# A change to a kernel

A Trainium2 kernel in raw Bass. Each change is traced through the code before it is run; then its result is given, and at the end why.

## The inputs

From the reference program:

~~~python
D_MODEL = 1024
BATCH = 1
SEQ = 256
DEPTH = 1
HEAD_DIM = 64
A_HEADS = 8
B_HEADS = 8
IDX_HEADS = 8
IDX_DIM = 64
DILATED_PATTERNS = ((128, 1), (512, 4), (2048, 16))
TOPK_MAX = 256
D_A = A_HEADS * HEAD_DIM
D_B = B_HEADS * HEAD_DIM
D_FF = ((8 * D_MODEL + 767) // 768) * 256
ROPE_THETA = 10000.0
RMS_EPS = 1e-6
BLOCK = 128
ATTN_SCALE = HEAD_DIM ** -0.5
IDX_SCALE = (IDX_DIM ** -0.5) * (IDX_HEADS ** -0.5)
IN_SPLITS = (D_A, D_A, D_A, D_B, HEAD_DIM, HEAD_DIM, IDX_HEADS * IDX_DIM, IDX_DIM, IDX_HEADS, D_MODEL, D_MODEL)
IN_OFFSETS = tuple(int(o) for o in np.cumsum(IN_SPLITS)[:-1])
D_IN = int(sum(IN_SPLITS))
MIX_WIDTH = D_MODEL
N_HEADS = (MIX_WIDTH // 2) // HEAD_DIM
N_KV_HEADS = 2
ATTN_WIDTH = N_HEADS * HEAD_DIM
KV_WIDTH = N_KV_HEADS * HEAD_DIM
CONV_CH = MIX_WIDTH - ATTN_WIDTH
CONV_GROUPS = CONV_CH // HEAD_DIM
CONV_W = 31
IN_WIDTH = ATTN_WIDTH + 2 * KV_WIDTH + 2 * CONV_CH
Q_BLOCK = 128
GRID_W = 64
ROPE_AXIS_DIM = HEAD_DIM // 2
def setup_inputs(seed=0):
    out = dict(first_inputs(seed))
    for name, value in second_inputs(seed + 1).items():
        if name != "x":
            out[name + "_2"] = value
    return out
def setup_inputs(seed=0):
    import zlib
    import numpy as np
    out = dict(_drawn_inputs(seed))
    spreads = {}
    factors = {'norm1_g_2': 3.384,
     'q_norm_g_2': 8.0,
     'k_norm_g_2': 8.0,
     'conv_b_2': 15.24,
     'conv_ln_g_2': 13.416,
     'conv_ln_b_2': 24.819,
     'norm2_g_2': 10.3,
     'final_g_2': 8.218}
    for name, (base, spread) in spreads.items():
        noise = np.random.default_rng([zlib.crc32(name.encode()), seed]).standard_normal(out[name].shape)
        drawn = base * np.exp(spread * noise) if base else spread * noise
        out[name] = __import__('jax').numpy.asarray(drawn.astype(out[name].dtype))
    for name, factor in factors.items():
        out[name] = (out[name] * factor).astype(out[name].dtype)
    return out
~~~

## The kernel

This version passes the check below. Parts that the changes do not touch are left out, as marked.

~~~python
from contextlib import ExitStack
import numpy as np
import concourse.bass as bass
from concourse import mybir
F32 = mybir.dt.float32
F32R = mybir.dt.float32r
U32 = mybir.dt.uint32
ALU = mybir.AluOpType
ACT = mybir.ActivationFunctionType
AX_X = mybir.AxisListType.X
P = 128
T = 256
TT = T // P
D = 1024
KD = D // P
HD = 64
NH = 8
FF = 2816
KF = FF // P
TOPK = 64
TAPS = 31
PAD = (TAPS - 1) // 2
POOL_TAPS = 17
PE_TAPS = 28
# ... lines 25 to 31 stand in the diff
NGATE = 2 * KD
CC = 4
EPS = 1e-6
NNORM = 6
TURNED = (0, 1, 3, 4)
SCALE = HD ** -0.5
IDX_SCALE = (HD ** -0.5) * (NH ** -0.5)
MASKED = -1e30
TAKEN = -3e38
GRAIN = 2048
POOL_CUTS = 4
RING = 3
GRANULES = (["qi0", "qi1", "small", "qb0", "qb1", "qa0", "qa1", "ka0", "ka1", "va0", "va1"]
# ... lines 45 to 52 left out
def slot_source(n):
# ... lines 54 to 57 left out
    i, first = int(i), n - int(i)
    if WIDE[kind]:
        return first + 2 * (i % 2), i // 2
    return first + 2 * (i // 2), i % 2
# ... lines 62 to 74 left out
C_ID, C_COS, C_SIN, C_ACOS, C_ASIN = 0, 128, 256, 384, 512
C_MEAN, C_IOTA, C_LOGC, C_CAUSAL = 640, 768, 784, 784 + 512
NCONST = 784 + 1024
G_NORM, G_QK, G_TAP, G_CONV, G_KEYS = 0, 32, 160, 160 + CC * TAPS, 160 + CC * TAPS + 3 * CC
NPARAM = G_KEYS + 2 * NKEY
def constants():
    c = np.zeros((P, NCONST), np.float32)
    c[:, C_ID:C_ID + P] = np.eye(P)
    half = HD // 2
# ... lines 84 to 86 left out
    for t in range(TT):
# ... lines 88 to 98 left out
        count = ((dist >= 0) & (dist <= P)).astype(np.int64)
        for dilation in (4, 16):
            count += (dist >= 0) & (dist % dilation == 0)
        c[:, C_LOGC + t * T:C_LOGC + (t + 1) * T] = np.where(count > 0, np.log(np.maximum(count, 1)), MASKED)
# ... lines 103 to 114 left out
    def plan(self, pool, name, bank=None):
# ... lines 116 to 121 left out
    def bank(self, name):
        return self.banks[self.at[name][0]]
# ... lines 124 to 138 left out
    def empty(self, ins, name, uses=1):
# ... lines 140 to 170 left out
        for half in range(2):
# ... lines 172 to 219 left out
    for half in range(2):
# ... lines 221 to 228 left out
        for half in range(2):
# ... lines 230 to 232 left out
        for half in range(2):
# ... lines 234 to 268 left out
        for half in range(2):
            ps.plan(None, ("mix", t, half), bank=(0, 1, 2, 5)[t * 2 + half])
def kernel_body(nc, x_in, stream, consts_in, params_in, norm_final, norm2_g, final_g,
                           peer_u, peer_v, out):
    with ExitStack() as ctx:
        def sb(name, shape, dt=F32):
            return ctx.enter_context(nc.sbuf_tensor(name, shape, dt))
        def sem(name):
            return ctx.enter_context(nc.semaphore(name))
# ... lines 278 to 324 left out
        u_rows = [at(f"u_row{i}", col, [P, D]) for i, col in enumerate(u_cols)]
        v_rows = [at(f"v_row{i}", col, [P, D]) for i, col in enumerate(v_cols)]
        assert RING == 3 and len(set(u_cols + v_cols)) == 4 * BATCHES
        assert r0 + 2048 + 128 + 256 <= x0
        X = at("residual", x0, [P, TT, D])
# ... lines 330 to 332 left out
        diag = at("diag", x0 + 2 * D, [P, ETOP, P])
# ... lines 334 to 337 left out
        hn = at("hn", x0 + 8 * D, [P, TT, D])
# ... lines 339 to 354 left out
        hot = full[:, 0, :].rearrange("p (w a b) -> p w a b", w=2, b=ETOP)
# ... lines 356 to 363 left out
        root = sb("root", [P, 2 * NNORM])
        rstd = sb("rstd", [P, 2 * NNORM])
# ... lines 366 to 378 left out
        s_top = sb("s_top", [P, 2, ETOP])
        s_idx = sb("s_idx", [P, 3, 2, ETOP], U32)
        c_top = sb("c_top", [P, 3, ETOP])
        c_best = at("c_best", c0 + 11 * ETOP, [P, ETOP])
        c_pos = sb("c_pos", [P, ETOP], U32)
        c_digit = sb("c_digit", [P, 2, ETOP], U32)
        c_part = sb("c_part", [P, 2, ETOP])
        expert = sb("expert", [P, 3, ETOP], U32)
        expert_v = at("expert_of_v", c0 + 8 * ETOP, [P, 3, ETOP], U32)
        c_scalars = sb("c_scalars", [P, 3, 3, 1])
        c_neg, c_sum, c_rs = (c_scalars[:, i] for i in range(3))
        c_exp = at("c_exp", c0, [P, 3, ETOP])
        dots = at("dots", c0 + 3 * ETOP, [P, 3, ETOP])
        gelu = at("gelu", c0 + 6 * ETOP, [P, ETOP])
        mixw = at("mixw", c0 + 7 * ETOP, [P, ETOP])
        ident = consts[:, C_ID:C_ID + P]
        mean_w = consts[:, C_MEAN:C_MEAN + P]
        iota = consts[:, C_IOTA:C_IOTA + 16]
        final_gain = consts[:, C_LOGC:C_LOGC + D]
# ... lines 398 to 408 left out
        ps = Psum(banks, filled, emptied)
# ... lines 410 to 419 left out
        final_done = sem("final_gain_in")
        merged_sum = sem("merged_sum")
        merged_high = sem("merged_high")
        root_done = sem("root_done")
# ... lines 424 to 442 left out
        dve_step = sem("dve_step")
# ... lines 444 to 459 left out
        best_expert = sem("best_expert")
        low_read = sem("low_part_of_wp0_read")
        first_experts = sem("first_half_of_experts")
        rstd_done = sem("token_rstd_done")
        u_free = sem("u_batches_free")
        v_free = sem("v_batches_free")
        u_in = [sem(f"u_in{m}") for m in range(BATCHES)]
        v_in = [sem(f"v_in{m}") for m in range(BATCHES)]
        experts_ready = sem("experts_ready")
        v_named = sem("experts_of_v_named")
# ... lines 470 to 478 stand in the diff
            return params[:, G_TAP + c * TAPS + tap:G_TAP + c * TAPS + tap + 1]
        def first_tap(eng, acc, c):
            return eng.tensor_scalar(acc, conv_in[:, c, 0:T], tap_weight(0, c),
                                     params[:, G_CONV + c:G_CONV + c + 1], ALU.mult, ALU.add)
        def next_tap(eng, out_ap, acc, tap, c):
            return eng.scalar_tensor_tensor(out_ap, conv_in[:, c, tap:tap + T], tap_weight(tap, c), acc, ALU.mult, ALU.add)
        def rows_of(rows, m):
            return rows[2 * m:2 * m + 2]
        def was_read(eng, n):
            name = GRANULES[n]
# ... lines 489 to 494 left out
        def _(sp):
            def load(n):
                r, source = n % RING, slot_source(n)
                if source is None:
                    sp.dma_start(raw[r][:, :], stream[n]).then_inc(weight_in[r], 16)
                    return
                first, half = source
                sp.dma_start(raw[r][:, :].rearrange("p (g n) -> p g n", g=2),
                             stream[first:first + 2, :, half * D:(half + 1) * D].rearrange("g p n -> p g n")).then_inc(weight_in[r], 16)
            sp.dma_start(X[:, 0, :], x_in[0:P, :]).then_inc(x_in_done[0], 16)
            sp.dma_start(consts[:, 0:P], consts_in[:, 0:P]).then_inc(ident_done, 16)
            sp.dma_start(X[:, 1, :], x_in[P:2 * P, :]).then_inc(x_in_done[1], 16)
            load(0)
            sp.dma_start(params[:, :], params_in).then_inc(consts_done, 16)
            load(1)
            sp.dma_start(consts[:, P:], consts_in[:, P:]).then_inc(tables_done, 16)
            load(2)
            def load_query(h):
                sp.dma_start(query_w[h][:, :], stream[NSPLIT + h]).then_inc(
                    weight_in[(NSPLIT + h) % RING] if h < RING else late_weight_in[h - RING], 16)
            for n in range(RING, NSPLIT):
                sp.wait_ge(split_done, n - RING + 1)
                load(n)
                if GRANULES[n] == "wp2":
                    ps.full(sp, ("conv", 3))
                    load_query(5)
            for h in range(RING):
                sp.wait_ge(split_done, NSPLIT + h - RING + 1)
                load_query(h)
            sp.wait_ge(conv_out, 2)
            for h in (6, 7):
                load_query(h)
            sp.wait_ge(low_read, 1)
# ... lines 528 to 538 stand in the diff
            mm = nc.tensor.matmul
            parts_read = [0]
            def mm3(out_ap, left, right, first, last, resumed=False):
                mm(out_ap, left[0], right[0], start=first, stop=False, skip_group_check=resumed)
                mm(out_ap, left[0], right[1], start=False, stop=False, skip_group_check=resumed)
                return mm(out_ap, left[1], right[0], start=False, stop=last, skip_group_check=resumed)
            def high_part(name):
                pe.wait_ge(high_done, GRANULES.index(name) + 1)
            def low_part(name):
                if name == LOW_ON_DVE:
# ... lines 549 to 565 left out
            everything = slice(None)
            def keep_warm(n, bank=y_bank):
                for _ in range(n):
                    mm(bank[:, 0:P], ident, ident, start=True, stop=True)
            def normed_turn(i):
                begin, between, end = BRIDGE[i]
                keep_warm(begin)
                for t, half in norm_pieces(i):
# ... lines 574 to 578 left out
                    for c in range(4):
                        k = 4 * half + c
                        ins = nc.tensor.transpose(bank[:, c * P:(c + 1) * P], xs[:, t, k * P:(k + 1) * P], ident)
# ... lines 582 to 591 left out
            def by_parts(name, ws, source, chunks, outs, shaped, first, last):
                def high_products(t):
                    if first:
                        ps.start(pe, outs[t])
                    out = shaped(outs[t])
                    for k, w in zip(chunks, ws[0]):
                        for x in source:
                            mm(out, x[:, k, t * P:(t + 1) * P], w, start=first and k == chunks[0] and x is source[0], stop=False)
                def low_products(t):
                    out = shaped(outs[t])
                    for k, w in zip(chunks, ws[1]):
                        ins = mm(out, source[0][:, k, t * P:(t + 1) * P], w, start=False, stop=last and k == chunks[-1])
# ... lines 604 to 609 left out
            def wide(name, source, outs, half, first, last):
# ... lines 611 to 613 left out
                return by_parts(name, ws, source, range(4 * half, 4 * half + 4), outs, shaped, first, last)
# ... lines 615 to 634 left out
            def channels(bank, c, w, col, source, chunks, first=0, beside=False):
                for k in chunks:
                    ins = mm3(bank[:, c * T:(c + 1) * T], cut(w, everything, k - first, slice(col, col + P)),
                              cut(source, everything, k), k == first and not beside, k == chunks[-1],
                              beside or chunks[0] > first)
# ... lines 640 to 647 left out
            def turn(source, name, n):
                bank = ps.start(pe, name)
                for c in range(n):
                    ins = nc.tensor.transpose(bank[:, c * P:(c + 1) * P], source(c), ident)
                ps.fill(ins, name)
            def turn_queries(name, b, count, tiles=range(TT)):
                for t in tiles:
                    pe.wait_ge(rotated_done, count + t)
# ... lines 656 to 836 left out
            def out_products(q, t, *parts):
                n, first, last = GRANULES.index(f"wp{q}"), q // 2 == 0, q // 2 == 1
                w_parts = [w[parts_slot(n)][:, :].rearrange("p (g k n) -> p k g n", g=2, k=4) for w in (w_hi, w_lo)]
                acc = ps.bank(("out2", t, q % 2))[:, :].rearrange("p (g n) -> p g n", g=2)
                for part in parts:
                    w = w_parts[part == "low weights"]
                    y = yT_lo if part == "low tokens" else yT_hi
                    for k in range(4):
                        ins = mm(acc, y[:, 4 * (q // 2) + k, t * P:(t + 1) * P], w[:, k], start=first and part == "high" and k == 0,
# ... lines 846 to 852 left out
            def turn_of_out(t, half):
# ... lines 854 to 856 left out
                for c in range(4):
                    k = 4 * half + c
                    ins = nc.tensor.transpose(bank[:, c * P:(c + 1) * P], X[:, t, k * P:(k + 1) * P], ident)
# ... lines 860 to 866 left out
            def query_of_tile(h, t, fresh=False, between=None):
# ... lines 868 to 870 left out
                for half in range(2):
                    if fresh:
                        ps.copied(pe, ("norm", 3, t, half))
                    for c in range(2):
                        if between and half == 0 and c == 1:
                            between()
                        for k in range(4 * half, 4 * half + 4):
                            ins = mm(bank[:, c * P:(c + 1) * P], w[:, k, c * P:(c + 1) * P], hT_whole[:, k, t * P:(t + 1) * P],
                                     start=c == 0 and k == 0, stop=k == KD - 1, skip_group_check=True)
                ps.fill(ins, name)
            def query_of_head(h):
                w = query_weights(h)
                bank = ps.start(pe, ("query", h))
                for c in range(2):
                    for k in range(KD):
                        ins = mm(bank[:, c * T:(c + 1) * T], w[:, k, c * P:(c + 1) * P], hT_whole[:, k, :], start=k == 0, stop=k == KD - 1)
                ps.fill(ins, ("query", h))
            def score_tile(bank, h, t, at):
                for i in range(2):
                    ins = mm(bank[:, at + i * NKEY:at + (i + 1) * NKEY], query[:, h % 2, i, t * P:(t + 1) * P], keysT[:, i, :],
# ... lines 891 to 939 left out
                        tile_scores(1, 1, freed=(match_done, 1))
                    else:
                        head_scores(m)
            def add_rows(accs, m, rows):
                for i, row in enumerate(rows):
                    for half in range(2):
                        ins = mm(accs[half][:, :], diag[:, 2 * m + i, :], row[:, half * 512:(half + 1) * 512],
                                 start=False, stop=True, skip_group_check=True)
                return ins
            for t in range(TT):
# ... lines 950 to 975 stand in the diff
            steps = [0]
            def settle(ins):
                steps[0] += 1
                ins.then_inc(act_step, 1)
                act.wait_ge(act_step, steps[0])
            warmed = [0]
            def warm(function):
                activation(spare[:, warmed[0]:warmed[0] + 1], consts[:, C_IOTA + 1:C_IOTA + 2], function)
                warmed[0] += 1
            def column(buf, n):
                return buf[:, n:n + 1]
            def square(source, t, half, n):
                settle(activation(full[:, 2 * t + half, :], source, ACT.Square, accum_out=sumsq[:, half, n:n + 1]))
            def first_part(n):
                settle(activation(column(var, n), sumsq[:, 0, n:n + 1], ACT.Copy, scale=1.0 / D, bias=EPS))
            def root_of_sums(n):
                activation(column(root, n), sumsq[:, 1, n:n + 1], ACT.Sqrt, scale=1.0 / D,
                           bias=column(var, n)).then_inc(root_done, 1)
            def norm_sums(i, name=None, halves=range(2)):
# ... lines 995 to 999 left out
                for t, half in [x for x in halves_in_order(name) if x[1] in halves]:
# ... lines 1001 to 1005 left out
                    square(X[:, t, half * 512:(half + 1) * 512], t, half, n)
                    if half == 0:
                        first_part(n)
                        continue
                    root_of_sums(n)
                if i == 0:
                    prepare("qi0", 0)
            def both_sums():
                warm(ACT.Sqrt)
                for t, half in halves_in_order("down"):
                    first, second = TT * 2 + t, TT * 3 + t
                    cols = slice(half * 512, (half + 1) * 512)
# ... lines 1018 to 1020 left out
                    square(X[:, t, cols], t, half, first)
                    if half == 0:
                        first_part(first)
                        settle(activation(column(var, second), sumsq[:, 0, first:first + 1], ACT.Copy, scale=EPS / D, bias=EPS * EPS))
                    else:
                        settle(activation(column(var, second), sumsq[:, 1, first:first + 1], ACT.Identity, scale=EPS / D,
                                          bias=column(var, second)))
                    act.wait_ge(gained, 2 * t + half + 1)
                    square(hn[:, t, cols], t, half, second)
                    if half == 0:
                        settle(activation(column(var, second), sumsq[:, 0, second:second + 1], ACT.Identity, scale=1.0 / D,
                                          bias=column(var, second)))
                    else:
                        root_of_sums(second)
                        root_of_sums(first)
            prepared = [0]
            def prepare(name, ahead=RING - 1):
                while prepared[0] <= min(GRANULES.index(name) + ahead, NSPLIT - 1):
# ... lines 1039 to 1045 left out
                    activation(w_hi[parts_slot(n)][:, :], raw[n % RING][:, :], ACT.Copy).then_inc(high_done, 1)
                    prepared[0] += 1
            def high_of_norm(i, halves=range(2)):
                for piece, (t, half) in enumerate(norm_pieces(i)):
# ... lines 1050 to 1052 left out
                    activation(hT_hi[:, 4 * half:4 * half + 4, t * P:(t + 1) * P],
                               ps.bank(("norm", i, t, half))[:, :].rearrange("p (c t) -> p c t", c=4), ACT.Copy).then_inc(ht_high, 1)
            def high_of_y(kind, base, t):
                bank = ps.full(act, ("y", kind, t))
                activation(yT_hi[:, base:base + 4, t * P:(t + 1) * P], bank[:, :].rearrange("p (c t) -> p c t", c=4),
                           ACT.Copy).then_inc(y_high, 1)
            def copy_turned(name, out_ap, scale=1.0):
                bank = ps.full(act, name)
                ps.empty(activation(out_ap, bank[:, :].rearrange("p (c t) -> p c t", c=4), ACT.Copy, scale=scale), name)
# ... lines 1062 to 1066 left out
            def attention(kind, index, base):
                todo = units(kind)
                for s in range(len(todo) + 1):
# ... lines 1070 to 1089 left out
                    if f is not None:
                        prepare(f"gate{f}")
                        bank = ps.full(act, ("gate", f))
                        ps.empty(activation(gates[:, 2 * f:2 * f + 2, :], bank[:, :].rearrange("p (c t) -> p c t", c=2),
                                            ACT.Copy), ("gate", f))
# ... lines 1095 to 1149 left out
            for c in range(KD):
                act.wait_ge(merged_sum, c + 1)
                activation(merged_hi[:, c, :], ps.bank(("up", c))[:, 0:T], ACT.Copy).then_inc(merged_high, 1)
# ... lines 1153 to 1158 left out
            def high_of_ff(j):
                act.wait_ge(ff_full, j + 1)
                activation(ff_hi[:, 2 * j:2 * j + 2, :], full[:, j % 4, :].rearrange("p (c t) -> p c t", c=2),
                           ACT.Copy).then_inc(ff_high, 1)
# ... lines 1163 to 1181 left out
            for n in range(2 * TT):
                t = n % TT
                name, cols = (("kv2", t), 2 * HD) if n < TT else (("q2", t), NH * HD)
# ... lines 1185 to 1188 left out
                activation(relu[:, n % 2, 0:cols], bank[:, 0:cols], ACT.Square).then_inc(head_sq_done, 1)
# ... lines 1190 to 1194 left out
                nh = cols // HD
# ... lines 1196 to 1198 left out
            ps.empty(activation(kT[:, :, :].rearrange("p w t -> p (w t)"), ps.full(act, name)[:, :], ACT.Copy), name)
# ... lines 1200 to 1205 left out
            for t in range(TT):
                mine = slice(t * P, (t + 1) * P)
# ... lines 1208 to 1210 left out
            for t in range(TT):
                mine = slice(t * P, (t + 1) * P)
                act.wait_ge(lnorm_done, t + 1)
                for c in range(CC):
                    ins = activation(conv_b[:, c, mine], conv_a[:, c, mine], ACT.Silu,
                                     bias=params[:, G_CONV + 2 * CC + c:G_CONV + 2 * CC + c + 1],
                                     scale=params[:, G_CONV + CC + c:G_CONV + CC + c + 1])
                settle(ins)
                activation(yT_hi[:, CC:2 * CC, mine], conv_b[:, :, mine], ACT.Copy).then_inc(conv_high, 1)
            act.dma_start(gain3, norm2_g).then_inc(gain2_done, 16)
            act.dma_start(final_gain, final_g).then_inc(final_done, 16)
            def sums_of_tile(t):
                n = TT * 4 + t
                for half in range(2):
                    ps.copied(act, ("out2", t, half))
                    square(X[:, t, half * 512:(half + 1) * 512], t, half, n)
                    if half == 0:
                        first_part(n)
                root_of_sums(n)
            def copy_query_tile(h, t):
                bank = ps.full(act, ("query", h, t))
                ps.empty(activation(query[:, h, :, t * P:(t + 1) * P], bank[:, 0:2 * P].rearrange("p (w t) -> p w t", w=2), ACT.Copy),
                         ("query", h, t))
            def copy_match_tile(h, t):
                bank = ps.full(act, ("match", h, t))
                act.wait_ge(rstd_done, t + 1)
                activation(match[:, t * NH + h, :], bank[:, 0:2 * NKEY], ACT.Copy, scale=column(rstd, TT * 4 + t)).then_inc(match_done, 1)
            def copy_query(h):
                bank = ps.full(act, ("query", h))
                ps.full(act, ("match", h - 2) if h > 3 else ("match", h - 2, 1))
                ps.empty(activation(query[:, h % 2, :, :], bank[:, :].rearrange("p (w t) -> p w t", w=2), ACT.Copy), ("query", h))
            def copy_match(h):
                bank = ps.full(act, ("match", h))
                for t in range(TT):
                    ins = activation(match[:, t * NH + h, :], bank[:, t * 2 * NKEY:(t + 1) * 2 * NKEY], ACT.Copy,
                                     scale=column(rstd, TT * 4 + t))
                ins.then_inc(match_done, 1 if h < NH - 1 else 1 + TT * NH)
            def expert_exp_and_gelu(g, b, first=False):
                act.wait_ge(experts_ready, g + 1)
                activation(c_exp[:, b, :], c_top[:, b, :], ACT.Exp, bias=c_neg[:, b, :], scale=column(rstd, TT * 4) if first else 1.0,
                           accum_out=c_sum[:, b, :]).then_inc(cexp_done, 1)
                act.wait_ge(u_free, g * BATCHES + 2 * BATCHES)
                activation(gelu[:, :], dots[:, b, :], ACT.Gelu_apprx_tanh).then_inc(gelu_done, 1)
            def diagonals(g, first=False):
                act.wait_ge(mixw_done, g + 1)
                for q in range(4):
                    if not first:
                        act.wait_ge(v_free, (g - 1) * BATCHES + (2 * q + 2))
                    for i in range(4 * q, 4 * q + 4):
                        ins = activation(diag[:, i, :], ident, ACT.Copy, scale=mixw[:, i:i + 1])
                    ins.then_inc(diag_done, 1)
# ... lines 1262 to 1271 left out
            for h in range(2, NH):
                copy_query(h)
                for m in scored_after(h):
                    if m == 1:
                        copy_match_tile(1, 1)
                    else:
                        copy_match(m)
                if h == 3:
                    expert_exp_and_gelu(0, 0, first=True)
                if h == 5:
                    diagonals(0, first=True)
            with act.Fori(1, TT * NH, 3) as g0:
                for i in range(3):
# ... lines 1285 to 1297 stand in the diff
            steps = [0]
            loop_step = dve.alloc_register("dve_loop_step")
            in_loop = [False]
            def step(ins):
                steps[0] += 1
                ins.then_inc(dve_step, 1)
            def step_done():
                if in_loop[0]:
                    dve.wait_ge(dve_step, loop_step)
                    dve.reg_add(loop_step, loop_step, 1)
                else:
                    dve.wait_ge(dve_step, steps[0])
            def settle(ins):
                step(ins)
                step_done()
            def column(buf, n):
                return buf[:, n:n + 1]
# ... lines 1315 to 1318 left out
            def norm_scale(n, done):
                dve.wait_ge(root_done, done)
                settle(v.reciprocal(column(rstd, n), column(root, n)))
            def scaled_tokens(t, source, n):
                for half in range(2):
                    cols = slice(half * 512, (half + 1) * 512)
                    v.tensor_scalar(xs[:, t, cols], source[:, t, cols], column(rstd, n), None, ALU.mult).then_inc(normed, 1)
            def norm(i):
                for t in range(TT):
                    n = TT * TURNED[i] + t
                    norm_scale(n, n + 1)
                    scaled_tokens(t, X, n)
# ... lines 1331 to 1344 left out
            def low_of_norm(i, half, t):
                name = ("norm", i, t, half)
                where = (slice(None), slice(4 * half, 4 * half + 4), slice(t * P, (t + 1) * P))
# ... lines 1348 to 1350 left out
            def residual(name, then=None, parts=None):
                for t, half in parts or halves_in_order(name):
                    bank = ps.full(dve, (name, t, half))
                    part = X[:, t, half * 512:(half + 1) * 512]
                    ps.empty(v.tensor_tensor(part, part, bank[:, :], ALU.add), (name, t, half))
                    if then:
                        ps.copied(dve, (name, t, half))
                        then(t, slice(half * 512, (half + 1) * 512))
            def rope(source, heads, t, out_ap):
# ... lines 1360 to 1366 left out
                if out_ap.shape == (P, n):
                    return v.tensor_tensor(out_ap, source, b, ALU.add)
                return v.tensor_tensor(out_ap, row(source, 2, n), row(b, 2, n), ALU.add)
# ... lines 1370 to 1394 left out
            def index_sum(n):
# ... lines 1396 to 1398 left out
                for i, h in enumerate(heads):
# ... lines 1400 to 1402 left out
                    else:
                        ins = v.scalar_tensor_tensor(score[:, t, 0:nk], part, wi[:, t, h:h + 1], score[:, t, 0:nk],
                                                     ALU.mult, ALU.add)
# ... lines 1406 to 1414 left out
            for t in range(TT):
                nk = (t + 1) * P
                settle(v.scalar_tensor_tensor(score[:, t, 0:nk], score[:, t, 0:nk], IDX_SCALE, table(C_CAUSAL, t, T)[:, 0:nk],
                                              ALU.mult, ALU.add))
# ... lines 1419 to 1432 left out
            def acc(c):
# ... lines 1434 to 1499 left out
            def conv_end():
# ... lines 1501 to 1503 left out
                v.tensor_tensor(conv_a[:, 2, :], conv_a[:, 2, :], conv_p[:, :], ALU.add).then_inc(parts_added, 1)
# ... lines 1505 to 1536 left out
            for c in range(KD):
# ... lines 1538 to 1543 left out
                v.tensor_tensor(bank[:, 0:T], bank[:, 0:T], other, ALU.add).then_inc(merged_sum, 1)
# ... lines 1545 to 1564 left out
            for t in range(TT):
                for w in range(2):
# ... lines 1567 to 1569 left out
                    last = v.tensor_tensor(four(turn_tab[:, t, 2 * w + 1, :]), four(table(C_ASIN, t)),
# ... lines 1571 to 1577 left out
            for i in range(4):
                cols = slice(i * 512, (i + 1) * 512)
# ... lines 1580 to 1582 left out
            def down_tile(t):
                residual("down", parts=[(t, 0), (t, 1)],
                         then=lambda t, cols: v.tensor_tensor(hn[:, t, cols], X[:, t, cols], gain2[:, cols], ALU.mult).then_inc(gained, 1))
# ... lines 1586 to 1598 left out
            dve.wait_ge(root_done, TT * 4)
# ... lines 1600 to 1603 left out
            def head_norm(n, bank, heads):
# ... lines 1605 to 1607 left out
                v.tensor_scalar(head_var[:, b, 0:heads], head_ss[:, b, 0:heads], 1.0 / HD, EPS, ALU.mult, ALU.add).then_inc(head_var_done, 1)
# ... lines 1609 to 1634 left out
            for t in range(TT):
# ... lines 1636 to 1644 left out
                v.tensor_tensor(rotated[:, 0, t, 0:2 * P].rearrange("p (h s w) -> p h s w", h=2, s=2), pair(a), pair(b),
                                ALU.add).then_inc(rotated_done, 1)
# ... lines 1647 to 1649 left out
            for t in range(TT):
# ... lines 1651 to 1655 left out
                v.tensor_tensor(rotated[:, 1, t, :], rotated[:, 1, t, :], tmp[:, 1, :], ALU.add).then_inc(rotated_done, 1)
# ... lines 1657 to 1687 left out
            def token_rstd(t):
                n = TT * 4 + t
                dve.wait_ge(root_done, n + 1)
                v.reciprocal(column(rstd, n), column(root, n)).then_inc(rstd_done, 1)
# ... lines 1692 to 1695 left out
            square = lambda ap: ap.rearrange("p (a b) -> p a b", a=ETOP)
# ... lines 1697 to 1699 left out
            def experts_of(cols, nth, ready):
# ... lines 1701 to 1709 left out
                v.scalar_tensor_tensor(expert[:, 0, cols], c_part[:, 0, cols], float(NKEY), c_part[:, 1, cols], ALU.mult,
                                       ALU.add).then_inc(ready, 1)
            def choose_eight():
# ... lines 1713 to 1719 left out
                v.scalar_tensor_tensor(expert[:, 0, 0:1], s_idx[:, 0, 0, 0:1], float(NKEY), s_idx[:, 0, 1, 0:1], ALU.mult,
                                       ALU.add).then_inc(best_expert, 1)
# ... lines 1722 to 1761 left out
            def best_experts(k, b):
# ... lines 1763 to 1765 left out
                if k == 1:
                    v.match_replace(cand[:, 1, :], c_best[:, 0:8], cand[:, 0, :], TAKEN)
                    return v.max_index(c_pos[:, 0:8], c_best[:, 0:8], cand[:, 0, :])
                if k == 2:
                    return v.max(c_best[:, 8:16], cand[:, 1, :])
                if k == 3:
                    return v.max_index(c_pos[:, 8:16], c_best[:, 8:16], cand[:, 1, :])
                if k == 4:
                    v.tensor_copy(c_top[:, b, :], c_best[:, :])
                    v.tensor_scalar(c_neg[:, b, :], c_best[:, 0:1], -1.0, None, ALU.mult)
# ... lines 1776 to 1782 left out
                return v.tensor_reduce(c_part[:, :, :], hot, AX_X, ALU.add)
            def name_experts(b):
                v.scalar_tensor_tensor(expert[:, b, :], c_part[:, 0, :], float(NKEY), c_part[:, 1, :], ALU.mult,
                                       ALU.add).then_inc(experts_ready, 1)
# ... lines 1787 to 1794 left out
            def dot_products(g, b, batches):
                for m in batches:
                    dve.wait_ge(u_in[m], g * PAIR_IN + PAIR_IN)
                    for i in range(2):
                        row_of_u = u_rows[2 * m + i][:, :]
                        ins = v.tensor_tensor_reduce(out=row_of_u, in0=row_of_u, in1=hn_tile[:, :], scale=1.0, scalar=0.0,
                                                     op0=ALU.mult, op1=ALU.add, accum_out=dots[:, b, 2 * m + i:2 * m + i + 1])
                    ins.then_inc(u_free, 1)
            def sum_of_exps(g, b):
                dve.wait_ge(cexp_done, g + 1)
                return v.reciprocal(c_rs[:, b, :], c_sum[:, b, :])
            def weights(g, b):
                dve.wait_ge(gelu_done, g + 1)
                if not (isinstance(g, int) and g == 0):
                    dve.wait_ge(diag_done, g * 4)
                v.scalar_tensor_tensor(mixw[:, :], c_exp[:, b, :], c_rs[:, b, :], gelu[:, :], ALU.mult,
                                       ALU.mult).then_inc(mixw_done, 1)
            def group(g, b, choice=True, weigh=True):
                other = (b + 2) % 3
                waiting = False
                for k in range(BATCHES):
                    if waiting:
                        step_done()
# ... lines 1818 to 1829 left out
                    if waiting:
                        step(ins)
                    dot_products(g, b, [k])
                if waiting:
                    step_done()
                if choice:
                    name_experts(other)
                if not (isinstance(g, int) and g < 2):
                    dve.wait_ge(v_in[BATCHES - 1], (g - 1) * PAIR_IN)
                name_v(b)
            v.memset(flag[:, :], 0.0).then_inc(u_free, BATCHES)
# ... lines 1841 to 1863 left out
            dot_products(0, 0, range(1, BATCHES))
# ... lines 1865 to 1875 left out
            with dve.Fori(0, TT, 1) as t:
                with dve.Fori(0, (NH - 2) // 3, 1) as q:
                    for i in range(3):
                        g = t * (NH - 2) + q * 3 + (2 + i)
                        dve.wait_ge(match_done, g + 5)
                        group(g, (2 + i) % 3)
                a_round = steps[0] - start
                dve.wait_ge(u_free, (t * (NH - 2) + NH) * BATCHES + BATCHES)
                settle(v.tensor_copy(hn_tile[:, :], hn[:, 1, :]))
            in_loop[0] = False
# ... lines 1886 to 1915 stand in the diff
                pool.wait_ge(high_done, n + 1)
                source = raw[r if from_raw is None else from_raw]
                step = cols // POOL_CUTS
                for i in range(POOL_CUTS):
                    cols = slice(i * step, (i + 1) * step)
                    ins = nc.gpsimd.tensor_tensor(w_lo[r][:, cols], source[:, cols], w_hi[r][:, cols].bitcast(F32), ALU.subtract)
                ins.then_inc(split_done, parts)
            def low_parts(begin, end):
                rounds = (end - begin) // RING
                with pool.Fori(0, rounds, 1) as q:
# ... lines 1926 to 1933 left out
            low_part(small, small % RING, cols=(KD - 1) * SMALL + T)
# ... lines 1935 to 1941 left out
            for tap in range(TAPS - POOL_TAPS, TAPS):
                first = tap == TAPS - POOL_TAPS
                if not first:
                    pool.wait_ge(pool_step, done)
                nc.gpsimd.tensor_scalar(conv_p[:, :] if first else conv_m[:, :], conv_in[:, 2, tap:tap + T], tap_weight(tap, 2),
                                        None, ALU.mult).then_inc(pool_step, 1)
                done += 1
                if not first:
                    pool.wait_ge(pool_step, done)
                    nc.gpsimd.tensor_tensor(conv_p[:, :], conv_p[:, :], conv_m[:, :], ALU.add).then_inc(pool_step, 1)
# ... lines 1952 to 1957 left out
            def gather(table_in, rows, arrived, b, m, last=None, pair=(0, 1)):
                named = expert if table_in is peer_u else expert_v
                for i in pair:
                    nc.gpsimd.indirect_dma_start(
                        rows[2 * m + i][:, :], None, table_in,
                        bass.IndirectOffsetOnAxis(ap=named[:, b, 2 * m + i:2 * m + i + 1], axis=0)).then_inc(arrived[m] if i == 0 or last is None else last, 16)
            def fetch_u(b, m, count):
                pool.wait_ge(u_free, count)
                gather(peer_u, u_rows, u_in, b, m)
            def fetch_v(b, m, count):
                pool.wait_ge(v_free, count)
                gather(peer_v, v_rows, v_in, b, m)
            def next_u(b, m):
                pool.wait_ge(u_free, u_count)
                pool.reg_add(u_count, u_count, 1)
                gather(peer_u, u_rows, u_in, b, m)
            def next_v(b, m):
                pool.wait_ge(v_free, v_count)
                pool.reg_add(v_count, v_count, 1)
                gather(peer_v, v_rows, v_in, b, m)
            pool.wait_ge(u_free, BATCHES)
            pool.wait_ge(best_expert, 1)
            gather(peer_u, u_rows, u_in, 0, 0, pair=(0,))
            pool.wait_ge(first_experts, 1)
            pool.wait_ge(part_read, PARTIAL.index("wp1") + 1)
            gather(peer_u, u_rows, u_in, 0, 0, pair=(1,))
            gather(peer_u, u_rows, u_in, 0, 1)
            ps.full(pool, ("out2", 1, 0))
            for m in range(2, BATCHES // 2):
                gather(peer_u, u_rows, u_in, 0, m)
            ps.full(pool, ("out2", 1, 1))
            pool.wait_ge(experts_ready, 1)
            for m in range(BATCHES // 2, BATCHES):
                gather(peer_u, u_rows, u_in, 0, m)
            def first_v(m):
                ps.full(pool, ("query", m, 1) if m < 2 else ("query", m))
                gather(peer_v, v_rows, v_in, 0, m)
# ... lines 1995 to 1998 left out
            for m in range(BATCHES):
                fetch_u(1, m, BATCHES + m + 1)
# ... lines 2001 to 2003 left out
            for m in range(BATCHES):
                fetch_u(2, m, 2 * BATCHES + m + 1)
# ... lines 2006 to 2011 left out
            pool.reg_mov(u_count, 3 * BATCHES + 1)
            pool.reg_mov(v_count, 1)
            with pool.Fori(0, (TT * NH - 4) // 3, 1):
                for i in range(3):
# ... lines 2016 to 2019 left out
                    for m in range(BATCHES):
                        next_v((1 + i) % 3, m)
                        next_u(i % 3, m)
            g = TT * NH - 1
            pool.wait_ge(v_named, g - 1)
            pool.wait_ge(experts_ready, g + 1)
            for m in range(BATCHES):
                fetch_v((g - 2) % 3, m, (g - 3) * BATCHES + m + 1)
                fetch_u(g % 3, m, g * BATCHES + m + 1)
            pool.wait_ge(v_named, g)
            for m in range(BATCHES):
                fetch_v((g - 1) % 3, m, (g - 2) * BATCHES + m + 1)
# ... lines 2032 to 2038 stand in the diff
def kernel(**inputs):
    import concourse.bacc as _bacc
    from concourse.bass_utils import run_bass_kernel_spmd as _run
    a = {k: np.asarray(x) for k, x in inputs.items()}
    w_in, w_in2 = a["w_in"][0], a["w_in_2"]
    ofs = np.cumsum([0, 512, 512, 512, 512, HD, HD, 512, HD, NH, D, D])
    qa, ka, va, qb, kb, vb, qi, ki, wi, ga, gb = [w_in[:, ofs[i]:ofs[i + 1]] for i in range(11)]
    chunked = lambda w: w.reshape(-1, P, w.shape[1]).transpose(1, 0, 2)
    granules = {}
    for name, w in (("qi", qi), ("qb", qb), ("qa", qa), ("ka", ka), ("va", va), ("wo", a["w_out"][0]), ("wp", a["w_out_2"]),
# ... lines 2049 to 2065 left out
    cols = lambda x: x.reshape(-1, P).T
    params = np.concatenate(
        [cols(a["norm_mix"]), cols(a["norm_ffn"]), cols(a["norm1_g_2"]), cols(a["norm2_g_2"]),
         np.broadcast_to(a["q_norm_g_2"], (P, HD)), np.broadcast_to(a["k_norm_g_2"], (P, HD)),
         a["conv_dw_2"][:, 0, :].T.reshape(CC, P, TAPS).transpose(1, 0, 2).reshape(P, CC * TAPS),
         cols(a["conv_b_2"]), cols(a["conv_ln_g_2"]), cols(a["conv_ln_b_2"]),
         a["peer_keys_2"].transpose(2, 0, 1).reshape(P, 2 * NKEY)], 1)
    arrays = {"x_in": a["x"].reshape(T, D), "stream": stream, "consts_in": constants(), "params_in": params,
              "norm_final": np.broadcast_to(a["norm_final"], (P, D)),
              "norm2_g": np.broadcast_to(a["norm2_g_2"], (P, D)), "final_g": np.broadcast_to(a["final_g_2"], (P, D)),
              "peer_u": a["peer_u_2"], "peer_v": a["peer_v_2"]}
# ... lines 2077 to 2085 left out
~~~

## The check

Each version is built for the chip and then run in the instruction-level simulator with its race detector on. The run must end, and the outputs must be finite and agree with the reference within bounds. A version can fail by a data race, a semaphore race, a deadlock, NaN or inf, wrong values, a read of memory that it has not written, or a refusal by the build. The simulator fills memory that was never written with NaN and refuses most reads of bytes that still belong to an earlier tile.

## Change 1, to the kernel above

~~~diff
--- before.py
+++ after.py
@@ -25,7 +25,8 @@
 TAPS_AT = (7, 3, 3, 3, 3, 3, 3, 3)
 TAP_BANK = (2, 0)
 NKEY = 128
-SHARE = (2, 4, 6, 7)
+SHARE = (1, 3, 5)
+SHARE_BEFORE = (1, 3, 5, 7)
 BATCHES = 8
 PAIR_IN = 2 * 16
 ETOP = 16
@@ -470,9 +471,12 @@
         cexp_done = sem("cexp_done")
         gelu_done = sem("gelu_done")
         mixw_done = sem("mixw_done")
+        mixed = sem("tile_1_mixed")
         diag_done = sem("diag_done")
-        share_done = sem("share_done")
         last_in = sem("last_row_in")
+        split_in = sem("odd_row_of_split_pair_in")
+        tile1_out = sem("tile_1_out_done")
+        tile1_rstd = sem("tile_1_rstd_done")
         fout_done = sem("fout_done")
         out_done = sem("out_done")
         def tap_weight(tap, c):
@@ -528,11 +532,15 @@
             load_query(4)
             sp.wait_ge(part_read, PARTIAL.index("wp0") + 1)
             load_query(3)
-            for t in range(TT):
-                for half in range(2):
-                    cols = slice(half * 512, (half + 1) * 512)
-                    sp.wait_ge(fout_done, 2 * t + half + 1)
-                    sp.dma_start(out[t * P:(t + 1) * P, cols], X[:, t, cols]).then_inc(out_done, 16)
+            sp.wait_ge(last_in, 16)
+            for half in range(2):
+                cols = slice(half * 512, (half + 1) * 512)
+                sp.wait_ge(fout_done, half + 1)
+                sp.dma_start(out[0:P, cols], X[:, 0, cols]).then_inc(out_done, 16)
+            for half in (1, 0):
+                cols = slice(half * 512, (half + 1) * 512)
+                sp.wait_ge(tile1_out if half == 0 else fout_done, 1 if half == 0 else 3)
+                sp.dma_start(out[P:2 * P, cols], X[:, 1, cols]).then_inc(out_done, 16)
             sp.wait_ge(out_done, 2 * 16 * TT)
         @block.tensor
         def _(pe):
@@ -950,26 +958,34 @@
                 accs = [ps.start(pe, ("mix", t, half)) for half in range(2)]
                 for half in range(2):
                     mm(accs[half][:, :], ident, X[:, t, half * 512:(half + 1) * 512], start=True, stop=True)
-                with pe.Fori(t * NH, (t + 1) * NH - t, 1) as g:
+                with pe.Fori(t * NH, (t + 1) * NH - 2 * t, 1) as g:
                     for m in range(BATCHES):
                         pe.wait_ge(v_in[m], g * PAIR_IN + PAIR_IN)
                         if m % 2 == 0:
                             pe.wait_ge(diag_done, g * 4 + (m // 2 + 1))
                         add_rows(accs, m, rows_of(v_rows, m)).then_inc(v_free, 1)
+            g = TT * NH - 2
+            for m in range(0, BATCHES, 2):
+                pe.wait_ge(v_in[m], (g + 1) * PAIR_IN)
+                pe.wait_ge(diag_done, g * 4 + (m // 2 + 1))
+                add_rows(accs, m, rows_of(v_rows, m)).then_inc(v_free, 2)
             g = TT * NH - 1
-            pe.wait_ge(diag_done, 4 * (g + 1))
-            for m in range(BATCHES - 1):
+            for m in range(BATCHES - 2):
                 if m not in SHARE:
+                    pe.wait_ge(diag_done, g * 4 + (m // 2 + 1))
                     pe.wait_ge(u_in[m], (g + 2) * PAIR_IN)
                     add_rows(accs, m, rows_of(u_rows, m))
-            pe.wait_ge(last_in, 16)
-            for half in range(2):
+            pe.wait_ge(diag_done, 4 * (g + 1))
+            def add_half(slot, half):
                 cols = slice(half * 512, (half + 1) * 512)
-                mm(accs[half][:, :], diag[:, ETOP - 1, :], u_rows[ETOP - 1][:, cols], start=False, stop=True, skip_group_check=True)
-                if half == 0:
-                    pe.wait_ge(share_done, 1)
-                mm(accs[half][:, :], ident, hn[:, 0, cols], start=False, stop=True,
-                   skip_group_check=True).then_inc(v_free, BATCHES // 2)
+                return mm(accs[half][:, :], diag[:, slot, :], u_rows[slot][:, cols], start=False, stop=True, skip_group_check=True)
+            for slot, arrived, count in ((ETOP - 4, u_in[BATCHES - 2], (g + 1) * PAIR_IN + 16),
+                                         (ETOP - 2, u_in[BATCHES - 1], (g + 1) * PAIR_IN + 16), (ETOP - 1, last_in, 16)):
+                pe.wait_ge(arrived, count)
+                for half in range(2):
+                    ins = add_half(slot, half)
+                    if slot == ETOP - 1:
+                        ins.then_inc(v_free, BATCHES // 2)
         @block.scalar
         def _(act):
             activation = nc.scalar.activation
@@ -1285,13 +1301,20 @@
                     expert_exp_and_gelu(g0 + i, (1 + i) % 3)
                     diagonals(g0 + i)
             warm(ACT.Sqrt)
-            for t in range(TT):
-                for half in range(2):
-                    act.wait_ge(v_free, BATCHES * NH * (t + 1) - (BATCHES // 2 if t and half == 0 else 0))
-                    square(ps.bank(("mix", t, half))[:, :], t, half, TT * 5 + t)
-                    if half == 0:
-                        first_part(TT * 5 + t)
-                root_of_sums(TT * 5 + t)
+            act.wait_ge(v_free, BATCHES * NH)
+            for half in range(2):
+                square(ps.bank(("mix", 0, half))[:, :], 0, half, TT * 5)
+                if half == 0:
+                    first_part(TT * 5)
+            root_of_sums(TT * 5)
+            for half in range(2):
+                act.wait_ge(mixed, half + 1)
+                square(X[:, 1, half * 512:(half + 1) * 512], 1, half, TT * 5 + 1)
+                if half == 0:
+                    first_part(TT * 5 + 1)
+            root_of_sums(TT * 5 + 1)
+            act.wait_ge(tile1_rstd, 1)
+            activation(X[:, 1, 0:512], hn[:, 1, 0:512], ACT.Copy, scale=column(rstd, TT * 5 + 1)).then_inc(tile1_out, 1)
         @block.vector
         def _(dve):
             v = nc.vector
@@ -1886,30 +1909,50 @@
             steps[0] = start + TT * (a_round * ((NH - 2) // 3) + 1)
             for g in (TT * NH - 2, TT * NH - 1):
                 group(g, g % 3, choice=False)
+            mixw_before = c_best
+            dve.wait_ge(mixw_done, TT * NH - 1)
+            settle(v.tensor_copy(mixw_before[:, :], mixw[:, :]))
             settle(sum_of_exps(TT * NH - 1, (TT * NH - 1) % 3))
             weights(TT * NH - 1, (TT * NH - 1) % 3)
             dve.wait_ge(mixw_done, TT * NH)
             acc = hn[:, 0, :]
+            def add_share(weight, row_of_v, slot, first=False):
+                w = weight[:, slot:slot + 1]
+                if first:
+                    settle(v.tensor_scalar(acc, row_of_v, w, None, ALU.mult))
+                else:
+                    settle(v.scalar_tensor_tensor(acc, row_of_v, w, acc, ALU.mult, ALU.add))
+            for m in SHARE_BEFORE:
+                dve.wait_ge(v_in[m], (TT * NH - 1) * PAIR_IN)
+                for slot in (2 * m, 2 * m + 1):
+                    add_share(mixw_before, v_rows[slot][:, :], slot, first=slot == 2 * SHARE_BEFORE[0])
             for m in SHARE:
-                dve.wait_ge(u_in[m], TT * NH * PAIR_IN + (PAIR_IN if m < BATCHES - 1 else 16))
-                for i in range(2 if m < BATCHES - 1 else 1):
-                    w, row_of_v = mixw[:, 2 * m + i:2 * m + i + 1], u_rows[2 * m + i][:, :]
-                    if m == SHARE[0] and i == 0:
-                        ins = v.tensor_scalar(acc, row_of_v, w, None, ALU.mult)
-                    else:
-                        ins = v.scalar_tensor_tensor(acc, row_of_v, w, acc, ALU.mult, ALU.add)
-                    if m == SHARE[-1]:
-                        ins.then_inc(share_done, 1)
-                    else:
-                        settle(ins)
-            dve.wait_ge(final_done, 16)
-            for t in range(TT):
-                n = TT * 5 + t
-                norm_scale(n, n + 1)
-                for half in range(2):
-                    cols = slice(half * 512, (half + 1) * 512)
-                    v.scalar_tensor_tensor(X[:, t, cols], ps.bank(("mix", t, half))[:, :], column(rstd, n), final_gain[:, cols],
-                                           ALU.mult, ALU.mult).then_inc(fout_done, 1)
+                dve.wait_ge(u_in[m], (TT * NH + 1) * PAIR_IN)
+                for slot in (2 * m, 2 * m + 1):
+                    add_share(mixw, u_rows[slot][:, :], slot)
+                if m == SHARE[0]:
+                    dve.wait_ge(final_done, 16)
+                    norm_scale(TT * 5, TT * 5 + 1)
+                    for half in range(2):
+                        cols = slice(half * 512, (half + 1) * 512)
+                        v.scalar_tensor_tensor(X[:, 0, cols], ps.bank(("mix", 0, half))[:, :], column(rstd, TT * 5), final_gain[:, cols],
+                                               ALU.mult, ALU.mult).then_inc(fout_done, 1)
+            dve.wait_ge(split_in, 16)
+            add_share(mixw, u_rows[ETOP - 3][:, :], ETOP - 3)
+            n = TT * 5 + 1
+            for half in range(2):
+                cols = slice(half * 512, (half + 1) * 512)
+                dve.wait_ge(v_free, BATCHES * NH * TT - (BATCHES // 2 if half == 0 else 0))
+                v.tensor_tensor(X[:, 1, cols], ps.bank(("mix", 1, half))[:, :], acc[:, cols], ALU.add).then_inc(mixed, 1)
+            dve.wait_ge(mixed, 2)
+            for half in range(2):
+                cols = slice(half * 512, (half + 1) * 512)
+                step(v.tensor_tensor(hn[:, 1, cols], X[:, 1, cols], final_gain[:, cols], ALU.mult))
+            step_done()
+            dve.wait_ge(root_done, n + 1)
+            v.reciprocal(column(rstd, n), column(root, n)).then_inc(tile1_rstd, 1)
+            dve.wait_ge(tile1_rstd, 1)
+            v.tensor_scalar(X[:, 1, 512:1024], hn[:, 1, 512:1024], column(rstd, n), None, ALU.mult).then_inc(fout_done, 1)
         @block.gpsimd
         def _(pool):
             def low_part(n, r, from_raw=None, cols=GRAIN, parts=1):
@@ -2032,7 +2075,7 @@
             pool.wait_ge(v_named, g + 1)
             for m in range(BATCHES):
                 pool.wait_ge(u_free, (g + 1) * BATCHES + m + 1)
-                gather(peer_v, u_rows, u_in, g % 3, m, last_in if m == BATCHES - 1 else None)
+                gather(peer_v, u_rows, u_in, g % 3, m, {BATCHES - 2: split_in, BATCHES - 1: last_in}.get(m))
 def _blocks(w, n):
     k = w.shape[0] // P
     return [w[:, i:i + n].reshape(k, P, n).transpose(1, 0, 2).reshape(P, k * n) for i in range(0, w.shape[1], n)]
~~~

### Trace

1. Hunks in order.
 - Constants: `SHARE` becomes (1, 3, 5); `SHARE_BEFORE = (1, 3, 5, 7)` is new.
 - Semaphores: `share_done` goes; `mixed`, `split_in`, `tile1_out`, `tile1_rstd` come.
 - SP: waits `last_in`, then stores X tile 0 by halves, then tile 1 half 1, then half 0.
 - PE: the tile 1 loop loses one group; group 14 adds even batches only; group 15 adds slots from `u_rows`; `v_free`, `diag_done`, `u_in`, `last_in`.
 - ACT: tile 0 squares from banks 0 and 1, tile 1 squares from X, final scaling of X[:, 1, 0:512].
 - DVE: copy of `mixw` into `c_best`, shares into `hn[:, 0]`, sums into X[:, 1], gain product in `hn[:, 1]`.
 - Pool: the odd row of batch 6 signals `split_in`, that of batch 7 `last_in`.

2. Is every expert row of group 14 added once? PE takes `range(0, BATCHES, 2)`: m = 0, 2, 4, 6, slots 0,1,4,5,8,9,12,13. DVE takes m = 1, 3, 5, 7, slots 2,3,6,7,10,11,14,15. That is all 16. The PE loop for t=1 runs `Fori(8, 14)`, g = 8 to 13; for t=0 it still runs 0 to 7. No group is lost or doubled.

3. Group 15: PE takes m = 0, 2, 4 (slots 0,1,4,5,8,9), then slots 12, 14, 15. DVE takes m = 1, 3, 5 (slots 2,3,6,7,10,11) and `ETOP - 3` = 13. All 16 again.

4. `v_free` by hand. After g = 0: 8; after g = 7: 64; after g = 13: 112. Group 14 adds 2 four times: 114, 116, 118, 120. Slot 15 adds 4 per half: 124, 128. DVE waits `BATCHES * NH * TT - 4` = 124 for half 0 and 128 for half 1. Half 0's last matmul carries the increment to 124, and the Trainium skill's TensorE page states that matmuls complete in program order, so every half-0 product has landed. Closed.

5. Can ACT overwrite `diag` before PE has read group 14? `diagonals(15)` waits 112 + (2q+2): 114, 116, 118, 120, and then rewrites slots 4q to 4q+3. PE reaches 114 after m = 0 (slots 0,1), and slots 2,3 are not read by PE in this group. For q = 3, 120 comes after slots 12,13. Each rewrite follows its reader.

6. In the other direction, PE waits for group 14 `g * 4 + (m // 2 + 1)` = 57 to 60. For group 15, m = 0, 2, 4 wait 61, 62, 63, covering slots 0-3, 4-7, 8-11; then 64 precedes slots 12, 14, 15. Correct slots are in place.

7. Gather counts. For `v_in[m]`, fifteen pairs end at 480; PE waits (14+1)*32 = 480 and DVE 15*32 = 480. For `u_in[m]`, sixteen u pairs give 512 and the last v pair 544; PE waits 17*32 and DVE (16+1)*32 = 544. Batches 6 and 7 add only 16, giving 528; PE waits 16*32+16 = 528. `.get(m)` is None below 6, so both rows of those batches count on `u_in`. The odd rows give `split_in` 16 and `last_in` 16, and both waits ask 16. Could an earlier gather meet 528? The dot products of group 15 waited 512 before `u_free` let the last gather start, so no older increment is outstanding.

8. Are `v_rows` overwritten while DVE reads group 14? The last gather's destination is `u_rows`, and Pool's last `fetch_v` is group 14 itself, guarded by counts 105 to 112, which PE's group 13 supplies. No later writer appears.

9. Does the copy into `c_best` hold group 14's weights? DVE waits `mixw_done` 15, the count that group 14 gives; `weights(15)` is issued after the settled copy. The line issuing `weights(14)` is left out of `group`, but the count orders the copy. `c_best` covers c0+176 to c0+192 elements; `c_exp`, `dots`, `gelu`, `mixw` and `expert_v` end at c0+176. Groups 14 and 15 have `choice=False`, so the printed choice code no longer uses it.

10. Accumulator `hn[:, 0]`: the first share is slot 2 with `first=True`, a plain product, so no stale value is added. Each `add_share` settles before the next read, which the skill's VectorE page requires for dependent neighbours. Is `dve_step` consistent? `steps[0]` is reset to the loop total before the last groups, and the new settles count onward from there one for one.

11. A deadlock around the tile 0 norm placed between shares? `norm_scale(10, 11)` needs `root_done` 11. ACT reaches it after `diagonals(15)`, which needs `mixw_done` 16 (issued before any share) and `v_free` 120 from PE group 14. PE group 14 needs `v_in` 480 and `diag_done` 60, neither depending on the shares. Pool's final gather needs `u_free` from dot products already issued. ACT next waits `mixed`, after its root of tile 0. No cycle.

12. PSUM: ACT squares banks 0 and 1, settled, before `root_done` 11; DVE reads those banks only after that. PE writes banks 2 and 5 for tile 1. DVE reads bank 2 at 124 while PE may write bank 5: different banks. `v.tensor_tensor` takes one PSUM input and one SBUF input, legal on VectorE.

13. X tile 1: PE reads it through `ident` at the start of t=1; DVE overwrites it after 124, later in PE's completion order. ACT waits `mixed` 1 then 2 for the halves; one in-order DVE stream increments it. DVE waits 2 before reading X for `hn[:, 1]`. Is `hn[:, 1]` still needed? Its loop copy to `hn_tile` was settled, and dot products read `hn_tile`.

14. Final writes. `step_done()` covers both gain products. `root_done` 12 follows both ACT squares of X. DVE's reciprocal raises `tile1_rstd`; ACT waits it before reading `hn[:, 1, 0:512]` and `rstd`, and before writing X half 0. DVE also waits it before scaling half 1. The two writes are disjoint and every old reader of X has finished. Value: (X + experts) * gain * rstd, as before.

15. Stores: tile 0 waits `fout_done` 1, 2; half 1 of tile 1 waits 3, the third DVE increment; half 0 waits `tile1_out` 1. The added `last_in` wait depends on Pool alone. Four stores give `out_done` 64 = 2*16*2. `share_done`'s only printed waiter went with it. `final_done` is waited before the first use of `final_gain`.

16. Weighing: slots, counts, buffer lifetimes and the wait graph all agree. The riskiest new access is ACT's overwrite of X[:, 1, 0:512] beside DVE's reads, closed by `act.wait_ge(tile1_rstd, 1)` after DVE's `step_done()`. What remains is the unprinted body of `group` and the layout lines. The forecast is a pass.

Verdict before the run: it passes the check (chance of passing: 90 in 100).

### Result

The version passed the check. It also gave the right result on a Trainium2 chip.

## Why change 1 passed

A near version failed with a data race:

~~~text
RaceCondition: Single-core race (core 0)
READ(mixw_143) without proper synchronization with prior op WRITE(mixw_143) which is DVE instruction #1440, but this READ is only synchronized with DVE instructions through #1435.
[cut]
~~~

From that version to this one:

~~~diff
--- before.py
+++ after.py
@@ -1911,4 +1911,5 @@
                 group(g, g % 3, choice=False)
             mixw_before = c_best
+            dve.wait_ge(mixw_done, TT * NH - 1)
             settle(v.tensor_copy(mixw_before[:, :], mixw[:, :]))
             settle(sum_of_exps(TT * NH - 1, (TT * NH - 1) % 3))
~~~

The easiest place to break is the new copy of group 14's weights, `settle(v.tensor_copy(mixw_before[:, :], mixw[:, :]))`. `mixw` is written in `weights` by a `v.scalar_tensor_tensor` that ends in `.then_inc(mixw_done, 1)` and is not settled, so the copy on the same engine needs its own wait.

The line that keeps it right is `dve.wait_ge(mixw_done, TT * NH - 1)`, a wait for 15. Each group adds one, so 15 is reached once groups 0 to 14 have written.

The near version lacks only that line. Its message names a READ of `mixw_143` against DVE instruction #1440, synchronized only through #1435. The writer is likely group 14's `weights`, and the reader likely this copy, since the differing line stands directly before it; the part of the message shown prints no reader id.

The rule comes from the message, and the Trainium skill's VectorE page agrees that program order on that engine does not make a read after write safe. The page also says that one intervening Vector op removes the stale read it measured. Whether the near version would fail on a chip is not run.

The next overwrite of `mixw`, `weights(15)`, is issued after the copy has settled.

The trace in hindsight. Step 9 decided it: "DVE waits `mixw_done` 15, the count that group 14 gives". It gives the cause that the near run shows. It leans on the unprinted call of `weights(14)` inside `group`, and says so; the passing run and the near message support it.

Step 15 is false in "depends on Pool alone". The gather that signals `last_in` first waits for `u_free` of 136 at m = 7, which DVE's dot products raise: 8 from the memset and 128 from sixteen groups. It makes no cycle, since those products precede the shares, as step 11 says.

Step 16 ranked ACT's overwrite of `X[:, 1, 0:512]` as riskiest, where the near run points at the `mixw` copy. The result settles the left-out body of `group` and the layout for this version.

To carry over. When a change adds a Vector read of a buffer whose Vector writer only increments a semaphore and is not settled, check that a wait that covers that write, or an explicit drain, stands before the read.
